# A change to a kernel

A Trainium2 kernel in raw Bass. Each change is traced through the code before it is run; then its result is given, and at the end why.

## The inputs

From the reference program:

~~~python
D_MODEL = 1024
BATCH = 1
SEQ = 256
DEPTH = 2
GRID_W = 64
CTX_LEN = 256
N_EVEN = (DEPTH + 1) // 2
N_ODD = DEPTH // 2
EPS = 1e-6
ROPE_HEAD_DIM = 64
ROPE_FREQS = ROPE_HEAD_DIM // 4
ROPE_BASE = 10000.0
SC_WIDTH = D_MODEL // 2
DA_HEADS = 4
DA_HEAD_DIM = ROPE_HEAD_DIM
DA_V_DIM = 2 * DA_HEAD_DIM
DA_QK_WIDTH = DA_HEADS * 2 * DA_HEAD_DIM
DA_WIDTH = DA_HEADS * DA_V_DIM
Q_BLOCK = 128
EVEN_SPLITS = (SC_WIDTH, 2 * SC_WIDTH, 3 * SC_WIDTH, 3 * SC_WIDTH + DA_QK_WIDTH, 3 * SC_WIDTH + 2 * DA_QK_WIDTH)
EVEN_IN = 3 * SC_WIDTH + 2 * DA_QK_WIDTH + DA_WIDTH
EVEN_OUT = SC_WIDTH + DA_WIDTH
POOL_WINDOWS = (2, 4, 8, 16)
POOL_RADII = tuple(w // 2 for w in POOL_WINDOWS)
POOL_GROUPS = 4
POOL_WIDTH = D_MODEL // 2
POOL_GROUP_DIM = POOL_WIDTH // POOL_GROUPS
RET_HEADS = 4
RET_QK_DIM = ROPE_HEAD_DIM
RET_V_DIM = 2 * RET_QK_DIM
RET_QK_WIDTH = RET_HEADS * RET_QK_DIM
RET_WIDTH = RET_HEADS * RET_V_DIM
RET_CHUNK = 128
ODD_OUT = POOL_WIDTH + RET_WIDTH
TOP_K = 4
def setup_inputs(seed=0):
    out = dict(first_inputs(seed))
    for name, value in second_inputs(seed + 1).items():
        if name != "x":
            out[name + "_2"] = value
    return out
def setup_inputs(seed=0):
    import zlib
    import numpy as np
    out = dict(_drawn_inputs(seed))
    spreads = {}
    factors = {'da_q_norm': 5.52,
     'da_k_norm': 4.811,
     'da_lq1': 7.666,
     'da_lk1': 8.0,
     'da_lq2': 6.449,
     'da_lk2': 8.0,
     'da_subln_g': 2.728,
     'pool_scale': 3.641,
     'ret_gn_g': 6.269,
     'ffn_conv_b': 8.0,
     'g_post_mix_2': 2.937,
     'attn_norm_w_2': 2.945,
     'hgrn_lb_2': 3.703,
     'hgrn_norm_w_2': 6.402,
     'g_post_ffn_2': 4.393,
     'b_router_2': 4.231,
     'b_gu_2': 8.0,
     'b_down_2': 8.0}
    for name, (base, spread) in spreads.items():
        noise = np.random.default_rng([zlib.crc32(name.encode()), seed]).standard_normal(out[name].shape)
        drawn = base * np.exp(spread * noise) if base else spread * noise
        out[name] = __import__('jax').numpy.asarray(drawn.astype(out[name].dtype))
    for name, factor in factors.items():
        out[name] = (out[name] * factor).astype(out[name].dtype)
    return out
~~~

## The kernel

This version passes the check below. Parts that the changes do not touch are left out, as marked.

~~~python
from contextlib import ExitStack
import numpy as np
import concourse.bass as bass
from concourse import mybir
ALU = mybir.AluOpType
ACT = mybir.ActivationFunctionType
AX = mybir.AxisListType
F32 = mybir.dt.float32
I32 = mybir.dt.int32
P = 128
D = 1024
DC = D // P
S = 256
# ... lines 14 to 19 left out
CAP = 64
MAXB = S * 4 // CAP + NE
RING = 12
LIGHTS = 5
NARROW = 7
SLOT = 2048
GUC = 8
# ... lines 27 to 38 left out
def offsets(spec):
    at, out = 0, {}
# ... lines 41 to 44 left out
VOFF, NV = offsets(VEC)
TOFF, NT = offsets(TAB)
# ... lines 47 to 83 left out
def program(nc, xin, vec, tab, late, brouter, mod_w, ev_w_in, ev_w_out, od_w_in, od_w_out, pool_w,
            ffn_w_up, ffn_w_down, w_ada, w_in2, w_out2, w_router, w_gu, w_down, out):
    with ExitStack() as ctx:
# ... lines 87 to 90 left out
        wring = sb("wring", [P, RING, SLOT])
        xT = sb("xT", [P, DC, T2])
        hT = sb("hT", [P, DC, T2])
        big = sb("big", [P, 24, T2])
        tmp = sb("tmp", [P, 6, T2])
        vecs = sb("vecs", [P, NV])
        tabs = sb("tabs", [P, NT])
        modv = sb("modv", [P, 3, 48, 2])
        gsc = sb("gsc", [P, 6, DC, 2])
        cs = sb("cs", [P, DC, 32])
        sel = sb("sel", [P, 64])
        sm = sb("sm", [P, 128])
# ... lines 103 to 112 left out
        def V(name, a=0, b=None):
            at, n = VOFF[name]
# ... lines 115 to 117 left out
        def C(name, a=0, b=None):
            at, n = TOFF[name]
# ... lines 120 to 137 left out
        w_used = sem("w_used")
        names = {}
        def G(name):
            if name not in names:
                names[name] = sem(name)
            return names[name]
# ... lines 144 to 156 left out
        def full(eng, key):
            b, n = turn[key]
            eng.wait_ge(bank_full[b], n + 1)
            return bank[b]
        def freed(eng, key):
            b, n = turn[key]
            eng.wait_ge(bank_free[b], n + 1)
        def release(ins, key):
            ins.then_inc(bank_free[turn[key][0]], 1)
        block = ctx.enter_context(nc.Block())
        def colsrc(w, c0, n=256, k0=0, k1=8):
            return (w[128 * k0:128 * k1, c0:c0 + n].rearrange("(k p) n -> p k n", p=P), (k1 - k0) * n)
# ... lines 169 to 242 left out
        extra, light, blocks, past, lights, key, scratch, before, fewer = [
            big[:, 14, P + NE * i:P + NE * i + NE] for i in range(9)]
# ... lines 245 to 266 left out
        PAIR_SLOT = {}
# ... lines 268 to 285 left out
        def _(pe):
            pending = [0]
            def mm(o, l, r, start, stop, inc=None):
                ins = pe.matmul(o, l, r, start=start, stop=stop, skip_group_check=True)
                if inc is not None:
                    ins.then_inc(inc, 1)
                elif pending[0]:
                    ins.then_inc(w_used, 1)
                    pending[0] -= 1
                return ins
            def claim(key, b=None):
                if b is None:
                    b = ringbank[0] % 4
                    ringbank[0] += 1
                turn[key] = (b, turns[b])
                if turns[b]:
                    pe.wait_ge(bank_free[b], turns[b])
                turns[b] += 1
                return bank[b], bank_full[b]
            def slot(src):
                stream.append(src)
                i, uses = place()
                pe.wait_ge(w_full[i], 16 * (uses + 1))
                return wring[:, i, :]
            def done():
                pending[0] += 1
            def stat(key, mat, srcs, waits):
                bk, fl = claim(key)
                for i, s in enumerate(srcs):
                    waits(i)
                    last = i == len(srcs) - 1
                    mm(bk[:, 0:s.shape[-1]], mat, s, i == 0, last, fl if last else None)
            def norm(n):
                T = NORM[n][2]
                if n in SUMS_FIRST:
# ... lines 321 to 325 left out
                    stat(("stat", n), ones, [hT[:, c, 0:T] for c in (0, 6, 7)], squares)
                else:
                    stat(("stat", n), ones, [hT[:, c, 0:T] for c in range(DC)],
# ... lines 329 to 331 left out
                if n in IN_NORM:
                    modulation(*IN_NORM[n])
                if n == 1:
                    turn_rows(0, 5)
            seen = [0]
            def hwait(n, c):
                if DC * n + c + 1 > seen[0]:
                    seen[0] = DC * n + c + 1
                    if c % 2:
# ... lines 341 to 347 stand in the diff
                    ws = slot((w[:, 2 * s:2 * s + 2, D * part:D * part + D], 2048)).rearrange("p (k n) -> p k n", k=2)
                    for k in range(2):
                        t = 2 * s + k
# ... lines 351 to 357 stand in the diff
                if i == 0:
                    pe.wait_ge(G("sel_set"), 1)
                pe.wait_ge(G("mod_acc"), summed[8 * i + 8])
                bk, fl = claim(("mr", m, part), 4 + part % 2)
                for x, acc in enumerate(ws):
                    last = x == len(ws) - 1
                    w = 2 if m == 2 else x
                    for g in range(4):
                        mm(bk[32 * g:32 * g + 32, 0:256], sel[:, 32 - w:64 - w], acc[:, 256 * g:256 * g + 256],
                           x == 0, last, fl if last and g == 3 else None)
            def turn_rows(m, part):
                freed(pe, ("mr", m, part))
                bk, fl = claim(("mod", m, part), 6 if m == 0 or (m == 1 and part % 2 == 0) else 7)
                for i in range(2):
                    ins = pe.transpose(bk[:, P * i:P * i + P], rows[:, part % 2, P * i:P * i + P], ident)
                ins.then_inc(fl, 1)
            def project(keys, src, n, T, wait=True, first=0, tok0=0):
                ws = slot(src).rearrange("p (k n) -> p k n", k=8)
                for cc, key in enumerate(keys):
                    bk, fl = claim(key)
                    for k in range(DC):
                        if wait:
                            hwait(n, k)
                        mm(bk[:, 0:T], ws[:, k, P * cc:P * cc + P], hT[:, k, tok0:tok0 + T],
                           k == 0, k == DC - 1, fl if k == DC - 1 else None)
                done()
            def project_rows(tag, w, c0, n, tiles, cols=range(2)):
                for s in cols:
                    ws = slot(colsrc(w, c0 + 256 * s)).rearrange("p (k n) -> p k n", k=8)
                    for tt in tiles:
                        bk, fl = claim((tag, s, tt))
                        for k in range(DC):
                            hwait(n, k)
                            mm(bk[:, 0:256], hT[:, k, P * tt:P * tt + P], ws[:, k, :],
                               k == 0, k == DC - 1, fl if k == DC - 1 else None)
                    done()
            def contract(tag, w, srcs, T, waits, behind=None, between=None):
                ng = (len(srcs) + 7) // 8
                for pair in range(4):
                    b2 = [claim((tag, 2 * pair + cc)) for cc in range(2)]
                    for g in range(ng):
                        k0, k1 = 8 * g, min(8 * g + 8, len(srcs))
                        ws = slot(colsrc(w, 256 * pair, 256, k0, k1)).rearrange("p (k n) -> p k n", n=256)
                        for cc in range(2):
                            for k in range(k0, k1):
                                if pair == 0 and cc == 0:
                                    waits(k)
                                last = k == len(srcs) - 1
                                mm(b2[cc][0][:, 0:T], ws[:, k - k0, P * cc:P * cc + P], srcs[k],
                                   k == 0, last, b2[cc][1] if last else None)
                                if behind and pair == 0 and cc == 0 and k == 3:
                                    behind()
                        done()
                    if between:
                        between(pair)
            def ffn_seven(l, T):
# ... lines 414 to 416 left out
                def product(i, name, o, mats, movs, start=False):
                    for k in range(4):
                        mm(o, mats[k], movs[k], start and k == 0, k == 3, G(f"st_prod{l}") if k == 3 else None)
                def weights(ws, kh, nh):
                    return [ws[:, 4 * kh + k, P * nh:P * nh + P] for k in range(4)]
                def sums(i, t):
                    return [WSUM[i % 2][:, t, k, :] for k in range(4)]
                def moving(kh, th):
                    return [hT[:, 4 * kh + k, half * th:half * th + half] for k in range(4)]
# ... lines 426 to 433 left out
                for i in range(NPAIR):
# ... lines 435 to 440 left out
                    own[i] = slot(colsrc(ffn_w_up[l], FFN * (i % 2) + 256 * (i // 2))).rearrange("p (k n) -> p k n", k=8)
# ... lines 442 to 444 left out
                    if i == 0:
                        for k in range(4):
                            hwait(n, k)
# ... lines 448 to 450 left out
                    if i == 0:
                        for k in range(4, 8):
                            hwait(n, k)
# ... lines 454 to 468 left out
                def between(pair):
                    if pair == 0:
                        turn_rows(*IN_NORM[n])
# ... lines 472 to 476 left out
                    if pair == 1:
                        turn_rows(1, 0)
                        reduce(1, 1)
                        reduce(1, 2)
                    if pair == 2:
                        turn_rows(1, 1)
                        turn_rows(1, 2)
                        reduce(1, 3)
                        reduce(1, 4)
                def between_late(pair):
                    if pair == 1:
                        reduce(2, 1)
                    if pair == 2:
                        turn_rows(2, 1)
                        reduce(2, 2)
                    if pair == 3:
                        turn_rows(2, 2)
# ... lines 494 to 496 left out
                         lambda j: pe.wait_ge(G(f"st_act{l}"), j + 1), late, between)
                ring_now[0] = RING
                PAIR_SLOT["back", l] = len(places) - 1
                for i in range(NARROW, RING):
                    ring_use[i][1] = PAIR_SLOT["back", l]
# ... lines 502 to 509 stand in the diff
            pe.wait_ge(G("lam_prod"), 1)
            mm(bk[:, 0:2], ones[0:64, :], sm[0:64, 0:2], True, True, fl)
            win = ev_w_in[0]
            def qk_stat(c):
                freed(pe, ("qk", c))
                stat(("qks", c), bd64, [tmp[:, c % 2, :]], lambda i: None)
            def qk_rot(c):
# ... lines 517 to 536 stand in the diff
                k0 = 0 if qt < 2 else S
                for m in range(2):
                    bk, fl = claim(("s", u, m), 4 + m)
                    mm(bk[:, 0:T2 - k0], Qh(h)[64 * m:64 * m + 64, P * qt:P * qt + P],
                       Kh(h)[64 * m:64 * m + 64, k0:T2], True, True, fl)
            def turn_p(u):
# ... lines 543 to 545 left out
                bk, fl = claim(("pt", u), 6)
# ... lines 547 to 549 left out
            def pv(u):
# ... lines 551 to 553 left out
                bk, fl = claim(("o", u))
                for i in range(nk):
                    mm(bk[:, 0:P], Vt(4 - nk + i)[:, P * h:P * h + P], tmp[:, 4 + u % 2, P * i:P * i + P],
                       i == 0, i == nk - 1, fl if i == nk - 1 else None)
            def fill(u, held):
                ws = held.rearrange("p (k n) -> p k n", k=8)
                if u < 4:
                    bk, fl = claim(("v0", 1, u))
                    for k in range(DC):
                        mm(bk[:, 0:256], hT[:, k, P * u:P * u + P], ws[:, k, :], k == 0, k == DC - 1,
                           fl if k == DC - 1 else None)
                else:
                    part, j = FILL[u]
                    bk, fl = claim(("g", part, j))
                    for k in range(DC):
                        mm(bk[:, :], ws[:, k, P * (j % 2):P * (j % 2) + P], hT[:, k, :], k == 0, k == DC - 1,
                           fl if k == DC - 1 else None)
            for u in range(len(UNITS) + 2):
                if u < len(UNITS):
                    scores(u)
                    if u == 0:
                        held = slot(colsrc(win, 2560 + 256))
                    elif u >= 4 and u % 2 == 0:
                        part, j = FILL[u]
                        held = slot(colsrc(win, 512 * part + P * j))
                    fill(u, held)
                    if u == 3 or (u >= 4 and u % 2):
                        done()
# ... lines 582 to 585 left out
            for h in range(4):
                stat(("os", h), ones, [hT[:, h, :]], lambda i: pe.wait_ge(G("o_squared"), h + 1))
# ... lines 588 to 593 left out
            turn_rows(1, 3)
            turn_rows(1, 4)
            norm(2)
            win = od_w_in[0]
            project([("rk", 0), ("rk", 1)], colsrc(win, 768), 2, T2)
            turn_rows(*IN_NORM[2])
            project([("rq", 0), ("rq", 1)], colsrc(win, 512), 2, S)
            project_rows("v1", win, 1024, 2, range(4))
# ... lines 602 to 636 left out
            ws = slot((pool_w[0].rearrange("g c d -> c g d"), 512))
# ... lines 638 to 648 left out
            win = w_in2[0]
# ... lines 650 to 677 left out
            def a_pv(pair):
# ... lines 679 to 682 left out
                for i in range(len(hs)):
                    for kt in range(qt + 1):
                        for u, (bk, fl) in zip(pair, bks):
                            h = A2[u][1][i]
                            q0 = 64 * (h % 2)
                            at = P * (i * (qt + 1) + kt)
# ... lines 689 to 769 left out
            for k in range(DC):
                s = k % 4
                hwait(5, k)
# ... lines 773 to 810 left out
            def kchunk(x, k):
                at = P * (k % 4) + CAP * (k // 4)
# ... lines 813 to 824 left out
            def turn_act(hf):
                for c in (2 * hf, 2 * hf + 1):
                    at = 256 * (c // 2) + c % 2
# ... lines 828 to 835 left out
            def bias():
# ... lines 837 to 839 left out
            def gate_up(ts, e, first=None):
                for t in ts:
                    ws = wslot(t, e)
# ... lines 843 to 851 left out
            def down(e, n, ss=range(4)):
                for s in ss:
                    if s < 2:
                        pe.wait_ge(G("m_ac"), 2 * n + s - 1)
                    ws = wslot(GUC + s, e).rearrange("p (j n) -> p j n", j=2)
# ... lines 857 to 911 left out
            bias()
# ... lines 913 to 915 left out
            with pe.Fori(1, nblk) as b:
# ... lines 917 to 929 left out
                bias()
# ... lines 931 to 942 left out
            for n, c in enumerate((0, 1, 2, 3, 6, 7, 4, 5)):
# ... lines 944 to 947 left out
                mm(bank[4][:, 0:S], ones, hT[:, c, 0:S], n == 0, n == DC - 1, G("fin_stat") if n == DC - 1 else None)
        @block.scalar
        def _(act):
# ... lines 951 to 955 left out
            def A(o, i, f, **kw):
                return act.activation(o, i, f, **kw)
            def rstd(key, o, n, width):
                bk = full(act, key)
                r = A(o, bk[:, 0:width], ACT.Ln, scale=1.0 / n, bias=C("eps"))
                release(r, key)
                freed(act, key)
                return A(o, o, ACT.Exp, scale=-0.5)
            def logs():
                act.preload_act_table_set("natural_log_exp_and_others")
            def norm_root(n, ready):
                m, part, T = NORM[n]
                if n in (0, 2, 4):
                    logs()
# ... lines 970 to 975 stand in the diff
                act.wait_ge(G("gsc"), n + 1)
# ... lines 977 to 984 stand in the diff
            def norm(n, ready):
                norm_root(n, ready)
                if n == 1:
                    take_rows(0, 5)
                norm_affine(n)
            def ffn_seven(l, T):
                half = T // 2
                for i in range(NPAIR + 1):
                    if i < NPAIR:
# ... lines 994 to 996 left out
                        A(PART[i % 2][0][:, 0:half], pair_banks(i, half)[0], ACT.Copy).then_inc(G(f"st_p1{l}"), 1)
                    jj = (i - 1) // 2
                    if i % 2:
                        act.wait_ge(G(f"st_out{l}"), i)
                        act.wait_ge(G(f"st_c11{l}"), i)
                        for c in range(2):
# ... lines 1003 to 1005 left out
                            A(tmp[:, j % 4, 0:T], COUT[0][:, c, 0:T], ACT.Identity, scale=V1(f"fcw_{l}", FC + j),
                              bias=V1(f"fcb_{l}", j)).then_inc(G(f"ffn_mid{l}"), 1)
                    if i < NPAIR:
# ... lines 1009 to 1014 left out
                        A(COUT[i % 2][:, 0, 0:half], pair_banks(i, half)[0], ACT.Copy).then_inc(G(f"st_c11{l}"), 1)
# ... lines 1016 to 1020 left out
            def take_rows(m, part):
                bk = full(act, ("mr", m, part))
                if part % 2 in in_rows:
                    full(act, in_rows[part % 2])
                in_rows[part % 2] = ("mod", m, part)
                release(A(rows[:, part % 2, :], bk[:, 0:256], ACT.Copy), ("mr", m, part))
            act.dma_start(vecs[:, 0:VLATE], vec[:, 0:VLATE]).then_inc(G("vecs_in"), 16)
            act.dma_start(tabs[:, 0:TLATE], tab[:, 0:TLATE]).then_inc(G("tabs_in"), 16)
            act.wait_ge(G("vecs_in"), 16)
# ... lines 1030 to 1045 stand in the diff
                rstd(("qks", c), tmp[:, 2 + c % 2, :], 64, T2).then_inc(G("qk_rstd"), 1)
            for c in range(8):
# ... lines 1048 to 1060 stand in the diff
            act.dma_start(vecs[:, VLATE:], vec[:, VLATE:]).then_inc(G("late_params"), 16)
            act.dma_start(tabs[:, TLATE:], tab[:, TLATE:]).then_inc(G("late_params"), 16)
            for tt in range(4):
                take_v(0, tt)
            def exps(u):
                h, qt = UNITS[u]
# ... lines 1067 to 1070 left out
                for m in range(2):
                    bk = full(act, ("s", u, m))
                    release(A(tmp[:, 2 * (u % 2) + m, 0:w], bk[:, 0:w], ACT.Exp, scale=0.125,
                              bias=sm[:, 8 + 8 * (u % 2) + m:9 + 8 * (u % 2) + m],
                              accum_out=sm[:, 10 + 8 * (u % 2) + m:11 + 8 * (u % 2) + m]), ("s", u, m))
            def copy_pt(u):
# ... lines 1077 to 1081 left out
                release(A(tmp[:, 4 + u % 2, 0:w], bk[:, 0:w], ACT.Copy), ("pt", u))
            def copy_o(u):
                h, qt = UNITS[u]
                bk = full(act, ("o", u))
                release(A(Oh(h)[:, P * qt:P * qt + P], bk[:, 0:P], ACT.Copy), ("o", u))
            def copy_c(j):
                bk = full(act, ("g", 1, j))
                release(A(big[:, 20 + j, :], bk[:, :], ACT.Copy), ("g", 1, j))
# ... lines 1090 to 1102 left out
            for h in range(4):
                A(hT[:, h, :], Oh(h), ACT.Square).then_inc(G("o_squared"), 1)
# ... lines 1105 to 1109 left out
            for part in range(5):
                take_rows(1, part)
# ... lines 1112 to 1114 left out
            link(A(sm[:, 24:32], vecs[:, VOFF["decf"][0]:VOFF["decf"][0] + 8], ACT.Exp))
            link(A(sm[:, 24:32], sm[:, 24:32], ACT.Copy, scale=-1.0))
            def decay(h):
# ... lines 1118 to 1121 left out
                A(RD[h], DISTF, ACT.Exp, scale=sm[:, 24 + h:25 + h])
                A(EXPB, DISTB, ACT.Exp, scale=sm[:, 28 + h:29 + h]).then_inc(G("decays"), 1)
            decay(0)
            for i in range(2):
                bk = full(act, ("rk", i))
                release(A(RK[i], bk[:, :], ACT.Copy), ("rk", i))
# ... lines 1128 to 1156 left out
            A(sm[:, 32:36], sm[:, 32:36], ACT.Sigmoid).then_inc(G("lb"), 1)
# ... lines 1158 to 1176 left out
            for h in range(4):
# ... lines 1178 to 1181 left out
                A(CAT2[4 + h], CAT2[4 + h], ACT.Exp, scale=-1.0).then_inc(G("exp_b"), 1)
# ... lines 1183 to 1187 left out
            def a_exp(u):
# ... lines 1189 to 1192 left out
                for i in range(len(hs)):
                    ins = A(tmp[:, u % 4, w * i:w * i + w], tmp[:, u % 4, w * i:w * i + w], ACT.Exp,
                            bias=st[:, i:i + 1], accum_out=st[:, 4 + i:5 + i])
# ... lines 1196 to 1270 left out
            for tt in range(2):
                act.wait_ge(G("neg_top"), tt + 1)
                A(rt[:, 32 * tt:32 * tt + 32], lg[:, tt, :], ACT.Exp, bias=sm[:, 104 + tt:105 + tt]).then_inc(G("gate_exp"), 1)
            take_h2(1)
            def take_rows_x(n):
                act.wait_ge(G("m_rows"), n)
                A(XS, bank[7][:, :], ACT.Copy).then_inc(G("m_rows_out"), 1)
            def take_columns(n):
                act.wait_ge(G("m_xn"), n - 2)
                act.wait_ge(G("m_lin"), n - 1)
                A(XG, XN, ACT.Copy).then_inc(G("m_xg"), 1)
            def sig(n):
                act.wait_ge(G("m_glu_in"), n)
                A(SI, GL, ACT.Sigmoid, scale=1.702).then_inc(G("m_sig"), 1)
            def take_act(n):
                for hf in range(2):
                    act.wait_ge(G("m_at"), 2 * n + hf - 1)
                    A(AC[:, S * hf:S * hf + S], bank[6 + hf][:, S * hf:S * hf + S], ACT.Copy).then_inc(G("m_ac"), 1)
            def take_g(n):
                act.wait_ge(G("m_gt"), n)
                A(SGT, bank[7][:, 0:S], ACT.Copy).then_inc(G("m_sgt"), 1)
# ... lines 1292 to 1307 left out
            for c in range(6):
                A(hT[:, c, 0:S], bank[c // 2][:, S * (c % 2):S * (c % 2) + S], ACT.Square).then_inc(G("fin_sq_act"), 1)
            act.wait_ge(G("fin_stat"), 1)
            link(A(tmp[:, 0, 0:S], bank[4][:, 0:S], ACT.Ln, scale=1.0 / D, bias=C("eps")))
            A(tmp[:, 0, 0:S], tmp[:, 0, 0:S], ACT.Exp, scale=-0.5).then_inc(G("fin_rstd"), 1)
        @block.vector
        def _(dve):
# ... lines 1315 to 1322 left out
            def TS(o, a, s1, s2, op0, op1=None):
                return v.tensor_scalar(o, a, s1, s2, op0, op1) if op1 is not None else v.tensor_scalar(o, a, s1, None, op0)
            def STT(o, a, s1, b, op0, op1):
                return v.scalar_tensor_tensor(o, a, s1, b, op0, op1)
            MUL, ADD, SUB = ALU.mult, ALU.add, ALU.subtract
            def modulation(m, part):
                w = 2 if m < 2 else 1
                key = ("mod", m, part)
                bk = full(dve, key)
                mv = modv[:, m, 8 * part:8 * part + 8, :].rearrange("p (g i) w -> p g i w", i=2)
                bs = V(f"mod_b{m}", 8 * part, 8 * part + 8).rearrange("p (g i) -> p g i", i=2)
                tr = bk[:, 0:256].rearrange("p (i g w) -> p g i w", i=2, g=4)
                for x in range(w):
                    ins = TT(mv[:, :, :, x], tr[:, :, :, 2 if m == 2 else x], bs, ADD)
                release(ins, key)
                if part % 3 == 1:
                    freed(dve, key)
                    gain = (("n1_0", "n2_0"), ("n1_1", "n2_1"), ("gpm", "gpf"))[m][part // 3]
                    STT(gsc[:, 2 * m + part // 3, :, 0:w], modv[:, m, 8 * part:8 * part + 8, 0:w], 1.0,
                        V(gain).unsqueeze(2).to_broadcast([P, DC, w]), ADD, MUL).then_inc(G("gsc"), 1)
            def norm(n):
                T = NORM[n][2]
                dve.wait_ge(G("rstd"), n + 1)
                for c in range(DC):
                    TT(hT[:, c, 0:T], xT[:, c, 0:T], tmp[:, 0, 0:T], MUL).then_inc(G("x_scaled"), 1)
# ... lines 1348 to 1376 left out
            def weight_sums(l, i):
                at, uses, last = places[PAIR_SLOT[l, i]]
                ws = wring[:, at, :].rearrange("p (k n) -> p k n", k=8)
                b11, b12, b21, b22 = ws[:, 0:4, 0:P], ws[:, 0:4, P:], ws[:, 4:8, 0:P], ws[:, 4:8, P:]
                t1, t2, t3, t4 = (WSUM[i % 2][:, t] for t in range(4))
                dve.wait_ge(w_full[at], 16 * (uses + 1))
# ... lines 1383 to 1388 left out
            def ffn_seven(l, T):
                n, half = 1 + 2 * l, T // 2
                def hidden_sums():
# ... lines 1392 to 1397 left out
                    TT(HSUM[2][:, :, 0:half], hT[:, 0:4, 0:half], hT[:, 0:4, half:T], SUB).then_inc(G(f"st_hsum{l}"), 1)
                    dve.wait_ge(G(f"st_hsum{l}"), 1)
                    TT(HSUM[3][:, :, 0:half], hT[:, 4:8, 0:half], HSUM[1][:, :, 0:half], SUB).then_inc(G(f"st_hsum{l}"), 1)
# ... lines 1401 to 1434 left out
                if l == 0:
                    modulation(0, 5)
# ... lines 1437 to 1450 left out
            def down_first():
# ... lines 1452 to 1454 left out
                modulation(*IN_NORM[1])
# ... lines 1456 to 1458 left out
                modulation(1, 0)
                accumulate(1, 4)
                residual_pair(("dn", 0), 0, 5, 2, T2)
                modulation(1, 1)
                modulation(1, 2)
                residual_pair(("dn", 0), 0, 5, 3, T2)
                modulation(1, 3)
                modulation(1, 4)
            def down_second():
                accumulate(2, 1)
                residual_pair(("dn", 1), 1, 5, 0, S)
                modulation(*IN_NORM[3])
# ... lines 1471 to 1473 left out
                modulation(2, 1)
                residual_pair(("dn", 1), 1, 5, 3, S)
                modulation(2, 2)
            v.memset(cs[:, :, :], 0.0).then_inc(G("cs_zero"), 1)
            link(v.memset(sel[:, :], 0.0))
            v.memset(sel[:, 32:33], 1.0).then_inc(G("sel_set"), 1)
            dve.wait_ge(G("vecs_in"), 16)
            TT(sm[0:64, 0:1], V("lq1")[0:64], V("lk1")[0:64], MUL)
            TT(sm[0:64, 1:2], V("lq2")[0:64], V("lk2")[0:64], MUL).then_inc(G("lam_prod"), 1)
# ... lines 1483 to 1492 stand in the diff
                    MUL, MUL).then_inc(G("qk_norm"), 1)
            def turn_pairs(x, t, key):
                bk = full(dve, key)
                release(TT(t, bk[:, 0:S], C("sin"), MUL), key)
                link(TT(x, x, C("cos"), MUL))
                return TT(x, x, t, ADD)
            for c2 in range(5):
                if c2 < 4:
                    qk_norm(2 * c2)
                    qk_norm(2 * c2 + 1)
# ... lines 1503 to 1510 stand in the diff
                o = 8 + 8 * (u % 2)
                for m in range(2):
                    bk = full(dve, ("s", u, m))
                    ins = v.tensor_reduce(sm[:, o + 6 + m:o + 7 + m], bk[:, 0:w], AX.X, ALU.max)
                link(ins)
                TS(sm[:, o:o + 2], sm[:, o + 6:o + 8], -0.125, None, MUL).then_inc(G("att_max"), 1)
            def att_p(u):
# ... lines 1518 to 1523 left out
                link(v.reciprocal(sm[:, o + 4:o + 6], sm[:, o + 2:o + 4]))
                link(TS(e1, e1, sm[:, o + 5:o + 6], sm[:, 4:5], MUL, MUL))
                STT(e0, e0, sm[:, o + 4:o + 5], e1, MUL, SUB).then_inc(G("att_p"), 1)
            def conv_gates(part, j):
                cx, y = big[:, 20 + j, :], Yc(j)
                if part == 2:
# ... lines 1530 to 1534 left out
                    yy, cc = seg(y, T2), seg(cx, T2)
                    link(STT(yy[:, :, 1:S], cc[:, :, 0:S - 1], V1("scw", j), yy[:, :, 1:S], MUL, ADD))
                    link(STT(yy[:, :, 0:S - 1], cc[:, :, 1:S], V1("scw", 8 + j), yy[:, :, 0:S - 1], MUL, ADD))
# ... lines 1538 to 1566 left out
            for kt in range(2):
                s_ = slice(S * kt, S * kt + S)
# ... lines 1569 to 1573 left out
                c_ = slice(T2 + S * kt, T2 + S * kt + S)
# ... lines 1575 to 1617 left out
            TS(sm[:, 36:40], sm[:, 32:36], -1.0, 1.0, MUL, ADD).then_inc(G("lb_rest"), 1)
            norm(4)
            dve.wait_ge(G("lb_rest"), 1)
            for h in range(4):
                freed(dve, ("frg", h))
                TS(KD[h], KE[h], sm[:, 36 + h:37 + h], sm[:, 32 + h:33 + h], MUL, ADD).then_inc(G("forget"), 1)
# ... lines 1624 to 1634 left out
            def gates(h):
# ... lines 1636 to 1640 left out
                TS(sm[:, 120:121], sm[:, 32:33], 1.0, None, MUL).then_inc(G("g_ready"), 1)
# ... lines 1642 to 1662 left out
            def hgrn_states(h):
# ... lines 1664 to 1682 left out
                TS(sm[:, 121:122], sm[:, 32:33], 1.0, None, MUL).then_inc(G("states"), 1)
# ... lines 1684 to 1704 left out
            TT(pgain, V("gqm"), modv[:, 2, 16:24, 0], MUL).then_inc(G("pgain"), 1)
# ... lines 1706 to 1721 left out
            for tt in range(2):
# ... lines 1723 to 1736 left out
                TS(sm[:, 122:123], sm[:, 32:33], 1.0, None, MUL).then_inc(G("neg_top"), 1)
# ... lines 1738 to 1776 left out
            link(v.tensor_tensor_reduce(out=scratch[mine, :], in0=blocks[mine, :], in1=C("ident", 0, NE)[mine, :],
                                        scale=1.0, scalar=0.0, op0=MUL, op1=ADD, accum_out=blocks_own))
# ... lines 1779 to 1794 left out
            TS(sm[:, 126:127], sm[:, 32:33], 1.0, None, MUL).then_inc(G("routed"), 1)
# ... lines 1796 to 1801 left out
            TS(sm[:, 124:125], sm[:, 32:33], 1.0, None, MUL).then_inc(G("tables"), 1)
            for tt in range(2):
                dve.wait_ge(G("gate_exp"), tt + 1)
                link(v.tensor_tensor_reduce(out=gate[:, tt, :], in0=rt[:, 32 * tt:32 * tt + 32], in1=msk[:, tt, :],
                                            scale=1.0, scalar=0.0, op0=MUL, op1=ADD,
# ... lines 1807 to 1809 left out
            TS(sm[:, 125:126], sm[:, 32:33], 1.0, None, MUL).then_inc(G("gates"), 1)
# ... lines 1811 to 1870 left out
            fgain = sm[:, 112:120]
            TT(fgain, V("gqf"), modv[:, 2, 40:48, 0], MUL)
# ... lines 1873 to 1878 left out
            TT(hT[:, 6:8, 0:S], y, y, MUL).then_inc(G("fin_sq_dve"), 1)
# ... lines 1880 to 1888 left out
        def _(pool):
            def sum_squares(n):
                T, base = NORM[n][2], 5 * SUMS_FIRST.index(n)
                for c in range(1, 6):
                    pool.wait_ge(G("x_squared"), DC * n + c + 1)
                    if c > 1:
                        pool.wait_ge(G("squares_summed"), base + c - 1)
                    pool.tensor_tensor(hT[:, 0, 0:T], hT[:, 0, 0:T], hT[:, c, 0:T], ALU.add).then_inc(
                        G("squares_summed"), 1)
            def norm_affine(n):
                m, part, T = NORM[n]
                pool.wait_ge(G("gsc"), n + 1)
# ... lines 1901 to 1909 stand in the diff
                    sum_squares(n)
                norm_affine(n)
            source = hT.rearrange("p (i c) t -> p i c t", i=2)
            target = XN.rearrange("p (c i s) -> p i c s", c=4, i=2)
            pool.wait_ge(G("tables"), 1)
            nblk = pool.value_load(total, min_val=NE, max_val=MAXB - 1)
            with pool.Fori(1, nblk) as b:
                pool.wait_ge(G("m_tok"), b)
                pool.wait_ge(G("m_xg"), b + 1)
                pool.tensor_tensor(PACE, IDS[0:1, 0:1], IDS[0:1, 1:2], ALU.add)
                for g in range(CAP // 16):
                    _, toks = nc.values_load_multi_w_load_instructions(
# ... lines 1922 to 1927 left out
            for c in range(DC - 1):
                pool.wait_ge(G("y_final"), c + 1)
                pool.tensor_tensor(xT[:, c, 0:S], xT[:, c, 0:S], YF[c], ALU.add).then_inc(G("x_final"), 1)
        @block.sync
        def _(sp):
# ... lines 1933 to 1964 left out
            at = PAIR_SLOT["down", 0] + NARROW - 1
            beside = {PAIR_SLOT["out"] + NARROW - 1: range(0, 8), at: range(8, 16), at + 1: range(16, 28),
                      at + 2: range(28, 38), at + 3: range(38, 48), PAIR_SLOT["down", 1] + NARROW - 1: range(48, 56),
# ... lines 1968 to 1981 left out
            with sp.Fori(1, NE) as turn:
                done = sp.value_load(ends[0:1, bass.ds(turn - 1, 1)], min_val=0, max_val=MAXB - 2)
                e = sp.value_load(turn_of[0:1, bass.ds(turn, 1)], min_val=0, max_val=NE - 1)
                for s in range(RING):
                    sp.wait_ge(G("moe_used"), done * RING + (s + 1))
# ... lines 1987 to 2036 left out
~~~

## The check

Each version is built for the chip and then run in the instruction-level simulator with its race detector on. The run must end, and the outputs must be finite and agree with the reference within bounds. A version can fail by a data race, a semaphore race, a deadlock, NaN or inf, wrong values, a read of memory that it has not written, or a refusal by the build. The simulator fills memory that was never written with NaN and refuses most reads of bytes that still belong to an earlier tile.

## Change 1, to the kernel above

~~~diff
--- before.py
+++ after.py
@@ -341,7 +341,7 @@
                         pe.wait_ge(G("h_odd"), 4 * n + c // 2 + 1)
                     else:
                         pe.wait_ge(G("h_even"), 4 * n + c // 2 + 1)
-            def modulation(m, part):
+            def modulation(m, part, give_back=True):
                 w = (mod_w[0], mod_w[1], w_ada[0])[m].rearrange("(p t) n -> p t n", t=8)
                 bk, fl = claim(("mr", m, part), 7)
                 for s in range(4):
@@ -351,7 +351,8 @@
                         for g in range(4):
                             mm(bk[32 * g:32 * g + 32, 0:256], cs[:, t, :], ws[:, k, 256 * g:256 * g + 256],
                                t == 0, t == 7, fl if t == 7 and g == 3 else None)
-                    done()
+                    if give_back:
+                        done()
             def reduce(m, part):
                 i = SUMMED.index((m, part))
                 ws = ACC[i]
@@ -502,8 +503,6 @@
             pe.wait_ge(G("tabs_in"), 16)
             norm(0)
             pe.wait_ge(G("cond"), 1)
-            modulation(0, 0)
-            turn_rows(0, 0)
             modulation(0, 1)
             turn_rows(0, 1)
             bk, fl = claim("lam")
@@ -517,20 +516,59 @@
                 pe.wait_ge(G("qk_norm"), c + 1)
                 bk, fl = claim(("rot", c), 4 + c % 2)
                 mm(bk[:, 0:S], rotm, big[:, c, 0:S], True, True, fl)
-            for c2 in range(4):
+            def project_first():
+                ws = slot(colsrc(win, 1536)).rearrange("p (k n) -> p k n", k=8)
+                bk, fl = claim(("qk", 0))
+                for k in range(DC):
+                    hwait(0, k)
+                    mm(bk[:, :], ws[:, k, 0:P], hT[:, k, :], k == 0, k == DC - 1, fl if k == DC - 1 else None)
+                modulation(0, 0, False)
+                bk, fl = claim(("qk", 1))
+                for k in range(DC):
+                    mm(bk[:, :], ws[:, k, P:2 * P], hT[:, k, :], k == 0, k == DC - 1,
+                       fl if k == DC - 1 else G("h_read") if k == 3 else None)
+                    if k == 5:
+                        turn_rows(0, 0)
+                freed(pe, ("mod", 0, 0))
+                bk, fl = claim("qk_shift")
+                for cc in range(2):
+                    for k in range(DC):
+                        mm(bk[:, 2 * cc:2 * cc + 2], ws[:, k, P * cc:P * cc + P], modv[:, 0, k, :], k == 0, k == DC - 1,
+                           fl if cc == 1 and k == DC - 1 else None)
+                for _ in range(5):
+                    done()
+            def project_second():
+                ws = slot(colsrc(win, 1792)).rearrange("p (k n) -> p k n", k=8)
+                for cc in range(2):
+                    bk, fl = claim(("qk", 2 + cc))
+                    for k in range(DC):
+                        if cc == 0:
+                            pe.wait_ge(G("h_shifted_odd" if k % 2 else "h_shifted_even"), k // 2 + 1)
+                        mm(bk[:, :], ws[:, k, P * cc:P * cc + P], hT[:, k, :], k == 0, k == DC - 1,
+                           fl if k == DC - 1 else None)
+                    if cc == 0:
+                        qk_stat(0)
+                        qk_stat(1)
+                done()
+            project_first()
+            project_second()
+            modulation(0, 2)
+            qk_rot(0)
+            qk_rot(1)
+            qk_stat(2)
+            qk_stat(3)
+            for c2 in (2, 3):
                 project([("qk", 2 * c2), ("qk", 2 * c2 + 1)], colsrc(win, 1536 + 256 * c2), 0, T2)
-                if c2:
-                    qk_rot(2 * c2 - 2)
-                    qk_rot(2 * c2 - 1)
+                qk_rot(2 * c2 - 2)
+                qk_rot(2 * c2 - 1)
                 qk_stat(2 * c2)
                 qk_stat(2 * c2 + 1)
-                if c2:
-                    turn_rows(0, 1 + c2)
-                if c2 < 3:
-                    modulation(0, 2 + c2)
+                turn_rows(0, c2)
+                modulation(0, 1 + c2)
             project_rows("v0", win, 2560, 0, range(4), (0,))
             qk_rot(6)
             qk_rot(7)
+            turn_rows(0, 4)
             def scores(u):
                 h, qt = UNITS[u]
                 pe.wait_ge(G("qk_rope"), 4 + h + 1)
@@ -970,6 +1008,8 @@
                 for c in range(DC):
                     ready(c)
                     A(hT[:, c, 0:T], xT[:, c, 0:T], ACT.Square).then_inc(G("x_squared"), 1)
+                if n == 0:
+                    act.wait_ge(G("tabs_in"), 16)
                 rstd(("stat", n), tmp[:, 0, 0:T], D, T).then_inc(G("rstd"), 1)
             def norm_affine(n):
                 m, part, T = NORM[n]
@@ -977,8 +1017,12 @@
                 for c in range(0, DC, 2):
                     act.wait_ge(G("x_scaled"), DC * n + c + 1)
                     for hf in range(T // S):
-                        ins = A(hT[:, c, S * hf:S * hf + S], hT[:, c, S * hf:S * hf + S], ACT.Identity,
-                                scale=gsc[:, n, c, hf:hf + 1], bias=modv[:, m, 8 * part + c, hf:hf + 1])
+                        h = hT[:, c, S * hf:S * hf + S]
+                        if n == 0:
+                            ins = A(h, h, ACT.Copy, scale=gsc[:, n, c, hf:hf + 1])
+                        else:
+                            ins = A(h, h, ACT.Identity, scale=gsc[:, n, c, hf:hf + 1],
+                                    bias=modv[:, m, 8 * part + c, hf:hf + 1])
                     ins.then_inc(G("h_even"), 1)
                 if n in IN_NORM:
                     take_rows(*IN_NORM[n])
@@ -1030,16 +1074,29 @@
             act.wait_ge(G("cs_zero"), 1)
             A(cs[:, :, 0:2], V("cin").rearrange("p (t w) -> p t w", w=2), ACT.Silu)
             A(cs[:, :, 2], V("c2"), ACT.Silu).then_inc(G("cond"), 1)
-            act.wait_ge(G("tabs_in"), 16)
             act.wait_ge(G("x_loaded"), 16)
             norm_root(0, lambda c: None)
-            take_rows(0, 0)
             take_rows(0, 1)
             norm_affine(0)
             act.dma_start(wr[:, :, :], w_router[0].rearrange("(k p) e -> p k e", p=P)).then_inc(G("router_in"), 16)
             act.dma_start(brow[:, :], brouter).then_inc(G("router_in"), 16)
             bk = full(act, "lam")
             release(A(sm[:, 2:4], bk[:, 0:2], ACT.Exp), "lam")
+            take_rows(0, 0)
+            freed(act, ("mod", 0, 0))
+            for c in range(1, DC, 2):
+                if c == 1:
+                    act.wait_ge(G("h_read"), 1)
+                if c == 5:
+                    full(act, ("qk", 1))
+                for hf in range(2):
+                    h = hT[:, c, S * hf:S * hf + S]
+                    ins = A(h, h, ACT.Identity, bias=modv[:, 0, c, hf:hf + 1])
+                ins.then_inc(G("h_shifted_odd"), 1)
+            bk = full(act, "qk_shift")
+            qk_shift = sm[:, 64:68]
+            release(A(qk_shift, bk[:, 0:4], ACT.Copy), "qk_shift")
+            freed(act, "qk_shift")
             def qk_rstd(c):
                 if c >= 2:
                     act.wait_ge(G("qk_norm"), c - 1)
@@ -1048,13 +1105,20 @@
                 bk = full(act, ("qk", c))
                 if c >= 2:
                     full(act, ("qks", c - 2))
-                A(big[:, c, :], bk[:, :], ACT.Copy)
-                release(A(tmp[:, c % 2, :], bk[:, :], ACT.Square), ("qk", c))
+                if c < 2:
+                    for hf in range(2):
+                        at, by = slice(S * hf, S * hf + S), qk_shift[:, 2 * c + hf:2 * c + hf + 1]
+                        A(big[:, c, at], bk[:, at], ACT.Identity, bias=by)
+                        ins = A(tmp[:, c % 2, at], bk[:, at], ACT.Square, bias=by)
+                else:
+                    A(big[:, c, :], bk[:, :], ACT.Copy)
+                    ins = A(tmp[:, c % 2, :], bk[:, :], ACT.Square)
+                release(ins, ("qk", c))
                 if c % 2:
                     qk_rstd(c - 1)
                     qk_rstd(c)
-                    if c < 7:
-                        take_rows(0, 2 + c // 2)
+                    if c > 1:
+                        take_rows(0, 1 + c // 2)
             def take_v(s, tt):
                 bk = full(act, ("v0", s, tt))
                 release(A(Vt(tt)[:, 256 * s:256 * s + 256], bk[:, 0:256], ACT.Copy), ("v0", s, tt))
@@ -1483,10 +1547,20 @@
             TT(sm[:, 32:36], V("hlb", 0, 4), V("hlb", 4, 8), SUB).then_inc(G("lb_diff"), 1)
             dve.wait_ge(G("tabs_in"), 16)
             norm(0)
-            modulation(0, 0)
             modulation(0, 1)
             freed(dve, "lam")
             TS(sm[:, 4:5], sm[:, 2:3], sm[:, 3:4], LAM0, SUB, ADD).then_inc(G("lam"), 1)
+            modulation(0, 0)
+            freed(dve, ("mod", 0, 0))
+            for c in range(0, DC, 2):
+                if c == 0:
+                    dve.wait_ge(G("h_read"), 1)
+                if c == 4:
+                    full(dve, ("qk", 1))
+                for hf in range(2):
+                    h = hT[:, c, S * hf:S * hf + S]
+                    ins = TS(h, h, modv[:, 0, c, hf:hf + 1], None, ADD)
+                ins.then_inc(G("h_shifted_even"), 1)
             def qk_norm(c):
                 dve.wait_ge(G("qk_rstd"), c + 1)
                 STT(big[:, c, :], big[:, c, :], V("qg") if c < 4 else V("kg"), tmp[:, 2 + c % 2, :],
@@ -1503,8 +1577,8 @@
                 if c2:
                     for c in (2 * c2 - 2, 2 * c2 - 1):
                         turn_pairs(big[:, c, 0:S], tmp[:, 4 + c % 2, 0:S], ("rot", c)).then_inc(G("qk_rope"), 1)
-                    if c2 < 4:
-                        modulation(0, 1 + c2)
+                    if c2 > 1:
+                        modulation(0, c2)
             def att_max(u):
                 h, qt = UNITS[u]
                 w = T2 if qt < 2 else S
@@ -1901,9 +1975,12 @@
                 for c in range(1, DC, 2):
                     pool.wait_ge(G("x_scaled"), DC * n + c + 1)
                     for hf in range(T // S):
-                        ins = pool.tensor_scalar(hT[:, c, S * hf:S * hf + S], hT[:, c, S * hf:S * hf + S],
-                                                 gsc[:, n, c, hf:hf + 1], modv[:, m, 8 * part + c, hf:hf + 1],
-                                                 ALU.mult, ALU.add)
+                        h = hT[:, c, S * hf:S * hf + S]
+                        if n == 0:
+                            ins = pool.tensor_scalar(h, h, gsc[:, n, c, hf:hf + 1], None, ALU.mult)
+                        else:
+                            ins = pool.tensor_scalar(h, h, gsc[:, n, c, hf:hf + 1], modv[:, m, 8 * part + c, hf:hf + 1],
+                                                     ALU.mult, ALU.add)
                     ins.then_inc(G("h_odd"), 1)
             for n in range(len(NORM)):
                 if n in SUMS_FIRST:
~~~

### Trace

1. Hunks in diff order.
 - PE `modulation` gains `give_back`, which gates `done()` (`w_used`).
 - PE start: `modulation(0, 0)` and its `turn_rows` leave the front.
 - PE: `project_first`, `project_second` and a reordered loop. This touches ring slots, banks 0-7, `h_read`, `h_shifted_*`, `modv[:, 0, k, :]` and one new ring claim, `"qk_shift"`.
 - ACT `norm_root`: the `tabs_in` wait moves to just before `rstd`.
 - ACT `norm_affine`: for n = 0 only the scale is applied (`ACT.Copy`).
 - ACT: late `take_rows(0, 0)`, odd chunks shifted, `sm[:, 64:68]` written.
 - ACT q/k loop: bias for c < 2; `take_rows(0, 1 + c // 2)`.
 - DVE: late `modulation(0, 0)`, even chunks shifted; `modulation(0, c2)` for c2 > 1.
 - Pool: scale only for n = 0.

2. Arithmetic. Chunks 0 and 1 of q/k are now W^T(scaled h), and the missing W^T(shift) is formed by `mm(bk[:, 2 * cc:2 * cc + 2], ws[:, k, P * cc:P * cc + P], modv[:, 0, k, :], ...)`. The output column is 2·cc + hf. ACT reads `qk_shift[:, 2 * c + hf:2 * c + hf + 1]`, so c = 1, hf = 1 takes column 3, the second half of the second projection. Both the copy and the `Square` take the bias before use. The second group's `start` clears bits in bank 0, but the PSUM page says it clears bits and not data, so columns 0 and 1 survive. Chunks 2 to 7 and v read the shifted hT. The values agree.

3. Can a shift land before the unshifted chunk has been read? `h_read` rises on qk 1, k = 3. Matmuls complete in program order (Trainium skill, TensorE page), so chunks 0-3 have been read by both projections. DVE does 0 and 2 after `dve.wait_ge(G("h_read"), 1)`, and 4 and 6 after `full(dve, ("qk", 1))`. ACT does 1 and 3, then 5 and 7, behind the same pair. The scaled writes came through `h_even` and `h_odd`, which PE awaited at `hwait(0, k)` for all eight chunks, so ACT's even writes reach DVE through PE, and Pool's odd writes reach ACT likewise. Ordered.

4. Can a shifted chunk be read too early? qk 2 waits `k // 2 + 1` on the right parity: k = 0 even 1, k = 1 odd 1, k = 7 odd 4. Each count rises on the hf = 1 instruction, the second of two on one FIFO engine. qk 3, qk 4 to 7 and v follow on PE. In `project` for c2 = 2, `hwait` emits nothing new because `seen` is already 8, and the shift waits already stand ahead.

5. Who writes `modv` part 0 before it is read? DVE's `modulation(0, 0)` releases bank 6 on its last add; DVE, ACT and PE each wait `freed(..., ("mod", 0, 0))`. The DVE page warns that same-engine program order does not make a read after write safe; the wait on its own release covers that. ACT's `freed(act, "qk_shift")` does the same for `sm[:, 64:68]`. Printed uses of `sm` are 0-5, 8-40 and 104 up; users in omitted lines cannot be checked.

6. Banks. Ring claims from the start: stat 0, lam 1, qk0 2, qk1 3, shift 0, qk2 1, qks0 2, qks1 3, qk3 0, qks2 1, qks3 2, qk4 3, qk5 0, qks4 1, qks5 2, qk6 3, qk7 0, qks6 1, qks7 2, then v0 on 3, 0, 1, 2.
 Shift needs the stat release from `rstd`; qk2 needs lam's Exp; qks0 needs qk0, already demanded by `qk_stat`; qk3 needs the shift copy, which ACT does before the q/k loop. Bank 7 carries mr parts 1, 0, 2, 3, 4, each after ACT's `take_rows` of the one before. Bank 6 carries mod 1, 0, 2, 3, 4 in DVE's order.

7. Is there a cycle at the start? PE: stat, mr(0,1), transpose(0,1), lam, qk0, mr(0,0), qk1 to k = 5, then `freed` on mr(0,0). ACT reaches `take_rows(0, 0)` after `norm_affine(0)` and lam's Exp. Those need x_scaled, gsc 1 (from DVE `modulation(0, 1)`, part % 3 == 1) and the lam matmul, all earlier. ACT then waits mod(0,0), which PE gives at k = 5 and DVE reads after lam. PE waits that release before the shift matmuls, and DVE needs nothing later for it. No cycle.

8. Middle of the loop. ACT c = 1 calls `qk_rstd(0)`, needing qks0; PE issues it between qk2 and qk3. ACT c = 3 calls `qk_rstd(2)`, needing `qk_norm` 1 and qks2. PE reaches qks2 after mr(0,2) and rotations 0 and 1, which need `qk_norm` 1 and 2, available from rstd 0 and 1. Then `take_rows(0, 2)` finds mr(0,2) full.
 PE c2 = 2: rotation 2 needs `qk_norm` 3 and bank 4 from rotation 0; DVE at c2 = 1 does both. `turn_rows(0, 2)` waits mr(0,2) and bank 6 free of mod(0,0). DVE then runs `modulation(0, 2)` at c2 = 2.

9. Last trips. ACT c = 7 takes part 4; PE issued mr(0,4) at c2 = 3, ahead of v0. v0's banks need qk6, qk7, qks6 and qks7 freed, all before that take. `turn_rows(0, 4)` follows rotations 6 and 7, and DVE's c2 = 4 takes part 4, giving gsc 2 for norm 1. `rows` reuse: part 2 awaits the transpose of 0, part 3 that of 1, part 4 that of 2; all come earlier on PE.

10. Ring accounting. Slots: mod(0,1) 0-3, q/k 4, mod(0,0) 5-8, q/k 9, mod(0,2) 10-13. After mod(0,1) one `done()` is outstanding and rides qk0 k = 0. With `give_back` False nothing is released until five `done()` calls after the shift matmuls; those ride qk2 k = 0..4. Five held slots fit in 12, and even in 7: slot 9 would need slot 2, long released. Increment order remains slot order, and all last reads precede the increments. The total slot count is unchanged, so `PAIR_SLOT` offsets keep their distance.

11. The `tabs_in` move. `C("eps")` is first used in `rstd`, just after the moved wait. The squares before it read xT under `x_loaded`, and the Silu calls read vecs. Closed.

12. Operand legality. `ACT.Copy` with a `[P, 1]` scale is the form that `norm_affine` now uses for n = 0. The ScalarE page allows per-partition pointers for scale; a builder rule special to Copy is not shown. `Square` and `Identity` with a pointer bias from PSUM are ordinary. Pool's one-op `tensor_scalar` has SBUF operands only. A 2-column fp32 matmul is within limits.

13. One suspicion stays partly open: `"qk_shift"` adds one ring claim, so from qk3 on every later `claim` without a bank rotates by one. Through `claim`, `full` and `release` this is harmless, since the four banks are interchangeable. Explicit claims on printed lines are 4 to 7. Direct use of low banks after this point (`pair_banks`, later stages) lies partly in omitted lines, so nothing is concluded from it.

14. No fault was found. The riskiest new access is the in-place shift of hT under a half-finished projection; the `G("h_read") if k == 3` increment and `full(..., ("qk", 1))` close it. The forecast is a pass, with the Copy scale operand and the rotated ring as remaining doubts.

Verdict before the run: it passes the check (chance of passing: 80 in 100).

### Result

The version passed the check.

## Why change 1 passed

A near version failed with a data race:

~~~text
RaceCondition: Single-core race (core 0)
READ(wring) without proper synchronization with prior op WRITE(wring) that updates w_full4 to 32, but this READ only waited on w_full4 >= 16. The prior op is SDMA packets on HWDGE queue of SP (qSPDynamicHW) engines 0,1,2,3,4,5,6,7,8,9,10,11,12,13,14,15 (#17 on engine 0).
Prior Instruction I-9550 :  SP DMACopy wait:S[w_used]>=5 out=[dt.float32@wring_set+8192:[[24576, 128], [1024, 2], [1, 1024]]] in=[dt.float32@in_mod_w_set+15360:[[49152, 128], [6144, 2], [1, 1024]]] queue=qSPDynamicHW mode=Copy oob_is_err=True cce_op=AluOpType.bypass single_packet=False ant_dge_precooked=True  update:S[w_full4]+=16
[cut]
~~~

From that version to this one:

~~~diff
--- before.py
+++ after.py
@@ -342,5 +342,5 @@
                     else:
                         pe.wait_ge(G("h_even"), 4 * n + c // 2 + 1)
-            def modulation(m, part):
+            def modulation(m, part, give_back=True):
                 w = (mod_w[0], mod_w[1], w_ada[0])[m].rearrange("(p t) n -> p t n", t=8)
                 bk, fl = claim(("mr", m, part), 7)
@@ -352,5 +352,6 @@
                             mm(bk[32 * g:32 * g + 32, 0:256], cs[:, t, :], ws[:, k, 256 * g:256 * g + 256],
                                t == 0, t == 7, fl if t == 7 and g == 3 else None)
-                    done()
+                    if give_back:
+                        done()
             def reduce(m, part):
                 i = SUMMED.index((m, part))
@@ -522,5 +523,5 @@
                     hwait(0, k)
                     mm(bk[:, :], ws[:, k, 0:P], hT[:, k, :], k == 0, k == DC - 1, fl if k == DC - 1 else None)
-                modulation(0, 0)
+                modulation(0, 0, False)
                 bk, fl = claim(("qk", 1))
                 for k in range(DC):
@@ -535,5 +536,6 @@
                         mm(bk[:, 2 * cc:2 * cc + 2], ws[:, k, P * cc:P * cc + P], modv[:, 0, k, :], k == 0, k == DC - 1,
                            fl if cc == 1 and k == DC - 1 else None)
-                done()
+                for _ in range(5):
+                    done()
             def project_second():
                 ws = slot(colsrc(win, 1792)).rearrange("p (k n) -> p k n", k=8)
~~~

The riskiest place is the ring give-back. `project_first` takes slot 4 for its q/k weights, then `modulation(0, 0, False)` takes slots 5 to 8, yet slot 4 is still read by qk 1 and the shift matmuls. `w_used` is only a count, so its fifth increment means slot 4, whichever slot was really finished.

In the near version `modulation(0, 0)` called `done()` per slot. After slot 5's block, the next matmul carried the fifth increment, before slot 4's last reads. The message shows it: the write waits `S[w_used]>=5`, lands at `wring_set+8192` (4 × `SLOT` 2048) and raises `w_full4` to 32, while the read waited only for 16. Source offset 15360 is 2 × 6144 + 3 × 1024, that is part 3, s = 1: stream slot 16, or 4 modulo `RING` 12. The READ is not named; likely a qk 1 or shift matmul.

Here `give_back=False` withholds those calls, and `for _ in range(5)` issues five after the last shift matmul. They ride qk2 at k = 0 to 4, after the last reads of slots 4 to 8; the TensorE page has matmuls complete in program order. The deciding rule, increments in slot order after last reads, comes from the code, confirmed by the message.

The trace in hindsight. The forecast was right. Step 10 decided it: five calls held back and "Increment order remains slot order". Step 10 took the refill threshold without the sync engine's lines, which are left out; the near message supplies it, since slot 16 waits for `w_used` 5. The pass settles step 12's doubt about `ACT.Copy` with a pointer scale for the build and simulator, and step 13's doubt about the rotated ring and step 5's about other `sm` users for the simulator. Chip behaviour is not run.

To carry over. When a ring's slots are given back through one counting semaphore and a change interleaves a longer-held slot with later ones, check that every increment follows slot order and the last read of the slot it counts for.
